# A change to a kernel

A Trainium2 kernel in raw Bass. Each change is traced through the code before it is run; then its result is given, and at the end why.

## The inputs

From the reference program:

~~~python
D_MODEL = 1024
BATCH = 1
SEQ = 512
DEPTH = 1
N_META = 16
HEAD_DIM = 64
FOX_HEADS = 8
FOX_WIDTH = FOX_HEADS * HEAD_DIM
RWKV_HEADS = 8
RWKV_WIDTH = RWKV_HEADS * HEAD_DIM
DECAY_LORA = 64
AAA_LORA = 64
GATE_LORA = 160
ATTN_BLOCK = 128
PEER_HEADS = 8
PEER_QDIM = 256
N_KEYS = 128
N_EXPERTS = N_KEYS * N_KEYS
PEER_TOPK = 16
PEER_CHUNK = 128
NORM_EPS = 1e-6
RWKV_GN_EPS = 64e-5
MASK_VALUE = -1e30
FOX_COLS = 3 * FOX_WIDTH + FOX_HEADS
RWKV_COLS = 3 * RWKV_WIDTH + DECAY_LORA + AAA_LORA + GATE_LORA
GATE_COLS = 2 * D_MODEL
IN_COLS = FOX_COLS + RWKV_COLS + GATE_COLS
kernel_name = 'fox_rwkv7_peer_hybrid_block'
_drawn_inputs = setup_inputs
def setup_inputs(seed: int = 0) -> dict:
    key = jax.random.key(seed)
    ks = iter(jax.random.split(key, 32))
    L = DEPTH
    def nrm(shape, scale):
        return scale * jax.random.normal(next(ks), shape, jnp.float32)
    def uni(shape, lo, hi):
        return jax.random.uniform(next(ks), shape, jnp.float32, lo, hi)
    return {
        'x': nrm((BATCH, SEQ, D_MODEL), 1.0),
        'meta_tokens': nrm((N_META, D_MODEL), 1.0),
        'norm1_g': 1.0 + nrm((L, D_MODEL), 0.02),
        'w_in': nrm((L, D_MODEL, IN_COLS), D_MODEL ** -0.5),
        'fox_q_norm': 1.0 + nrm((L, FOX_HEADS, HEAD_DIM), 0.02),
        'fox_k_norm': 1.0 + nrm((L, FOX_HEADS, HEAD_DIM), 0.02),
        'fox_f_bias': 4.0 + nrm((L, FOX_HEADS), 0.5),
        'rwkv_mu': uni((L, RWKV_COLS), 0.0, 1.0),
        'rwkv_w0': uni((L, RWKV_WIDTH), -6.0, -1.0),
        'rwkv_w_up': nrm((L, DECAY_LORA, RWKV_WIDTH), 0.1),
        'rwkv_a0': nrm((L, RWKV_WIDTH), 0.1),
        'rwkv_a_up': nrm((L, AAA_LORA, RWKV_WIDTH), 0.5 * AAA_LORA ** -0.5),
        'rwkv_g_up': nrm((L, GATE_LORA, RWKV_WIDTH), GATE_LORA ** -0.5),
        'rwkv_k_k': 0.85 + nrm((L, RWKV_WIDTH), 0.05),
        'rwkv_k_a': 1.0 + nrm((L, RWKV_WIDTH), 0.05),
        'rwkv_r_k': nrm((L, RWKV_HEADS, HEAD_DIM), 0.1),
        'rwkv_ln_g': 1.0 + nrm((L, RWKV_WIDTH), 0.02),
        'rwkv_ln_b': nrm((L, RWKV_WIDTH), 0.02),
        'w_branch_fox': nrm((L, FOX_WIDTH, D_MODEL), FOX_WIDTH ** -0.5),
        'w_branch_rwkv': nrm((L, RWKV_WIDTH, D_MODEL), RWKV_WIDTH ** -0.5),
        'w_out': nrm((L, D_MODEL, D_MODEL), D_MODEL ** -0.5),
        'norm2_g': 1.0 + nrm((L, D_MODEL), 0.02),
        'peer_w_q': nrm((L, D_MODEL, PEER_HEADS * PEER_QDIM), D_MODEL ** -0.5),
        'peer_sub_k1': nrm((L, N_KEYS, PEER_QDIM // 2), (PEER_QDIM // 2) ** -0.5),
        'peer_sub_k2': nrm((L, N_KEYS, PEER_QDIM // 2), (PEER_QDIM // 2) ** -0.5),
        'peer_u': nrm((L, N_EXPERTS, D_MODEL), D_MODEL ** -0.5),
        'peer_v': nrm((L, N_EXPERTS, D_MODEL), 0.5),
    }
def setup_inputs(seed=0):
    import zlib
    import numpy as np
    out = dict(_drawn_inputs(seed))
    spreads = {}
    factors = {'fox_q_norm': 5.257, 'fox_k_norm': 5.183, 'rwkv_ln_g': 2.832, 'rwkv_ln_b': 2.907}
    for name, (base, spread) in spreads.items():
        noise = np.random.default_rng([zlib.crc32(name.encode()), seed]).standard_normal(out[name].shape)
        drawn = base * np.exp(spread * noise) if base else spread * noise
        out[name] = __import__('jax').numpy.asarray(drawn.astype(out[name].dtype))
    for name, factor in factors.items():
        out[name] = (out[name] * factor).astype(out[name].dtype)
    return out
~~~

## The kernel

This version passes the check below. Parts that the changes do not touch are left out, as marked.

~~~python
import itertools
from contextlib import ExitStack
import numpy as np
import concourse.bass as bass
from concourse import mybir
F32 = mybir.dt.float32
F32R = mybir.dt.float32r
BF16 = mybir.dt.bfloat16
U32 = mybir.dt.uint32
ALU = mybir.AluOpType
ACT = mybir.ActivationFunctionType
AX = mybir.AxisListType
P = 128
# ... lines 14 to 23 left out
NQ = SEQ // P
# ... lines 25 to 37 left out
FOX_IN_RECURRENCE = 6
# ... lines 39 to 50 left out
PH = 8
NK = 128
TOPK = 16
NCHUNK = 128
ND = 3
TD = ND * P
UPH = 13
USLOT = 5
GSLOT = 2
NRC = PH * UPH + 2
NCAND = 88
GBUF_R = 8
# ... lines 63 to 69 stand in the diff
    return nc.tensor.matmul(out, a[0], b[1], start=False, stop=stop)
class Chain:
    def __init__(self, eng, sem, base=0):
        self.eng, self.sem, self.base, self.n = eng, sem, base, 0
    def __call__(self, instruction):
        self.n += 1
        instruction.then_inc(self.sem, 1)
        self.eng.wait_ge(self.sem, self.base + self.n)
def projection_tensors(nc, keep, ctx):
    def sb(name, shape, dt=F32):
        keep[name] = ctx.enter_context(nc.sbuf_tensor(name, shape, dt))
    def sem(name):
        s = ctx.enter_context(nc.semaphore(name))
        keep["spent"].append(s.num)
        return s
# ... lines 85 to 89 left out
    keep["w_in"] = [sem(f"w_arrived{s}") for s in range(3)]
    for name in ("w_hi", "w_lo", "z_done", "gate_out"):
        keep[name] = sem(name)
def attention_tensors(nc, keep, ctx):
    def sb(name, shape, dt=F32):
        keep[name] = ctx.enter_context(nc.sbuf_tensor(name, shape, dt))
# ... lines 96 to 99 left out
def weight_splits(nc, d, keep):
# ... lines 101 to 105 left out
    def split_hi(act, n):
        act.wait_ge(w_in[n % 3], n // 3 * 16 + 16)
        if n >= 3:
            act.wait_ge(z_done, n - 2)
        nc.scalar.copy(wh[:, n % 3], wraw[:, n % 3]).then_inc(w_hi, 1)
    def split_lo(dve, n):
        dve.wait_ge(w_hi, n + 1)
        nc.vector.tensor_tensor(wl[:, n % 3], wraw[:, n % 3], wh[:, n % 3].bitcast(F32), ALU.subtract).then_inc(w_lo, 1)
    return load, split_hi, split_lo
def gate_tiles(nc, keep, g_ps):
# ... lines 116 to 124 left out
        mm = matmul3(nc, g_ps[:, g % 2], (wh[:, s, k], wl[:, s, k]), (xh[:, k, X], xl[:, k, X]), k == 0, k == KD - 1)
        if k == KD - 1:
            mm.then_inc(z_done, 1)
    def copy(act, g):
        act.wait_ge(z_done, NFIRST + g + 1)
        nc.scalar.copy(zG[:, g], g_ps[:, g % 2]).then_inc(gate_out, 1)
    return product, copy
def norm_and_project(nc, d, keep):
# ... lines 133 to 138 left out
    with ExitStack() as ctx:
        def sb(name, shape, dt=F32):
            return ctx.enter_context(nc.sbuf_tensor(name, shape, dt))
        def sem(name):
            s = ctx.enter_context(nc.semaphore(name))
            keep["spent"].append(s.num)
            return s
# ... lines 146 to 154 left out
        side = ctx.enter_context(nc.psum_tensor("ps_side", [P, 2, 512], F32))
        load, split_hi, split_lo = weight_splits(nc, d, keep)
# ... lines 157 to 165 left out
        def place(n):
# ... lines 167 to 345 left out
                    nc.tensor.transpose(side[:, 0, j * P:j * P + P], zv[:, m, j * P:j * P + P], keep["ident"][:])
                nc.tensor.transpose(side[0:16, 1, 0:P], zv[:, m, 512:T], keep["ident"][:]).then_inc(v_turned, 1)
# ... lines 348 to 368 left out
def fox_attention(nc, d, keep):
# ... lines 370 to 384 left out
    with ExitStack() as ctx:
        def sb(name, shape, dt=F32):
            return ctx.enter_context(nc.sbuf_tensor(name, shape, dt))
        def sem(name):
            s = ctx.enter_context(nc.semaphore(name))
            keep["spent"].append(s.num)
            return s
# ... lines 392 to 402 left out
        load, split_hi, split_lo = weight_splits(nc, d, keep)
        gate_product, gate_copy = gate_tiles(nc, keep, g_ps)
        (scores, maxed, expd, inverted, turned, pt_ready, pv_done, scaled, y_out, diffed, shifted) = (
            sem("f_" + n) for n in (
                "scores", "maxed", "expd", "inverted", "turned", "pt_ready", "pv_done", "scaled", "y_out", "diffed",
                "shifted"))
# ... lines 409 to 521 left out
                    nc.tensor.transpose(pt_ps[:, j * P:j * P + P], pr[:, b, j * P:j * P + P], keep["ident"][:])
                mm = nc.tensor.transpose(pt_ps[0:16, 512:640], pr[:, b, (i + 1) * P:(i + 1) * P + 16], keep["ident"][:])
# ... lines 524 to 529 left out
                return nc.tensor.transpose(pt_ps[:, 640:768], yf[:, i], keep["ident"][:])
# ... lines 531 to 555 left out
def rwkv_inputs(nc, d, keep):
# ... lines 557 to 559 left out
    with ExitStack() as ctx:
        def sb(name, shape, dt=F32):
            return ctx.enter_context(nc.sbuf_tensor(name, shape, dt))
        def sem(name):
            s = ctx.enter_context(nc.semaphore(name))
            keep["spent"].append(s.num)
            return s
# ... lines 567 to 578 left out
        load, split_hi, split_lo = weight_splits(nc, d, keep)
# ... lines 580 to 714 left out
def rwkv_recurrence(nc, d, keep):
# ... lines 716 to 724 left out
    with ExitStack() as ctx:
        def sb(name, shape, dt=F32):
            return ctx.enter_context(nc.sbuf_tensor(name, shape, dt))
        def sem(name):
            s = ctx.enter_context(nc.semaphore(name))
            keep["spent"].append(s.num)
            return s
# ... lines 732 to 742 left out
        off = sb("off", [P, NP4, C])
        toks = sb("toks", [P, 2, 3, NP4, HD])
        rhs = sb("rhs", [P, NP4, HD])
# ... lines 746 to 758 stand in the diff
        NSTEP = 2
        def order(scale, prepare, level, recur):
            for c in range(NCH):
# ... lines 762 to 780 left out
        @block.sync
        def _(sp):
            sp.dma_start(mgram[:], d["mgram"]).then_inc(loaded, 16)
# ... lines 784 to 794 stand in the diff
            for i in range(NGATE):
                pool.wait_ge(offs, (level_number(1 + i // 2, NLEV - 1) + i % 2) * 2 + 1)
                if i > 0:
# ... lines 798 to 801 left out
        def _(act):
            def scale(c, b):
                t = slice(c * C, c * C + C)
                if c >= 2:
                    act.wait_ge(scaled, 4 * c - 4)
                    act.wait_ge(turned, 3 * c - 3)
                nc.scalar.activation(ex[:, b, 0], L[:, :, t], ACT.Exp).then_inc(exps, 1)
                nc.scalar.activation(ex[:, b, 1], L[:, :, t], ACT.Exp, scale=-1.0).then_inc(exps, 1)
                nc.scalar.activation(ex[:, b, 2, :, 1:C], L[:, :, c * C:c * C + C - 1], ACT.Exp).then_inc(exps, 1)
                nc.scalar.copy(vt[:, b], zT[:, ZRV:ZRV + 4, t]).then_inc(exps, 1)
            def fox_copy(c, lv):
                p = fox_piece(c, lv)
                if p is not None and p % PIECES == PIECES - 1:
                    act.wait_ge(fox_done, p // PIECES + 1)
                    nc.scalar.copy(gated[:, p // PIECES], ps[:, FOX]).then_inc(fox_out, 1)
            def prepare(c, b):
                for n, (j, bank) in enumerate(TURN):
                    act.wait_ge(turned, 3 * c + n + 1)
                    x = ps[0:C, bank].rearrange("c (p e f) -> c p e f", p=NP4, e=2)
                    for e in range(2):
                        nc.scalar.copy(toks[e * HD:e * HD + C, b, j], x[:, :, e]).then_inc(tok_out, 1)
# ... lines 823 to 837 left out
        def _(dve):
# ... lines 839 to 866 left out
            def level(c, b, lv):
                n = c * NLEV + lv
                for g in range(2):
                    dve.wait_ge(offs, n * 2 + g + 1)
                    nc.vector.tensor_tensor(off[0:R, g * HP:g * HP + HP],
                                            ps[0:R, OFF[g], 0:HP * C].rearrange("p (a b) -> p a b", a=HP),
                                            mlev[0:R, lv:lv + 1].broadcast_to([R, HP, C]), ALU.mult).then_inc(off_out, 1)
                if lv in (1, 2) and c < NCH - 1:
                    scale(c + 1, 1 - b, lv - 1)
                for g in range(2):
                    dve.wait_ge(grown, n * 2 + g + 1)
                    x0 = kinds(lv)[0]
                    i = inv[0:R, b, x0:2, g * HP:g * HP + HP]
                    nc.vector.tensor_tensor(i, i, ps[0:R, 4 + g, x0 * HP * C:2 * HP * C].rearrange(
                        "p (x a b) -> p x a b", x=2 - x0, a=HP), ALU.add).then_inc(grown_out, 1)
            def recur(c, b, lv):
                if lv == 3 and c < NCH - 1:
# ... lines 884 to 889 left out
                    nc.vector.tensor_tensor(new, ps[:, 7, 0:256].rearrange("p (a b) -> p a b", a=NP4),
                                            old, ALU.add).then_inc(s_add, 1)
                    dve.wait_ge(s_add, c + 1)
                    dve.wait_ge(last_made, 1)
# ... lines 894 to 899 left out
            dve.wait_ge(started, 1)
            scale(0, 0, 0)
# ... lines 902 to 908 stand in the diff
        def _(pe):
            pe.wait_ge(started, 2)
            def heads(pairs=range(NP4)):
                return [(p, slice(e * HD, e * HD + HD), slice(e * HD, e * HD + C)) for p in pairs for e in range(2)]
            def fox_product(c, lv):
# ... lines 914 to 917 left out
                if p == 0:
                    pe.wait_ge(wb_in, 16)
# ... lines 920 to 925 left out
            def prepare(c, b):
                pe.wait_ge(scaled, 4 * c + 3)
                if c >= 1:
                    pe.wait_ge(tok_out, 6 * c)
                for p, f, t in heads():
                    mm = nc.tensor.matmul(ps[t, 0, p * 96:p * 96 + 96], bt[f, b, p], ar[f, c % 3, p], start=True, stop=True)
                mm.then_inc(gram, 1)
                pe.wait_ge(scaled, 4 * c + 4)
                for p, f, t in heads():
                    mm = nc.tensor.matmul(ps[t, 1, p * 96:p * 96 + 96], kt[f, b, p], ar[f, c % 3, p], start=True, stop=True)
                mm.then_inc(gram, 1)
# ... lines 937 to 950 left out
                        mm = nc.tensor.transpose(ps[0:C, bank, p * P:p * P + P], (kt, bt, vt)[j][:, b, p], keep["ident"][:])
# ... lines 952 to 1012 left out
def mix_and_residual(nc, d, keep):
# ... lines 1014 to 1017 left out
    LATE = range(FOX_IN_RECURRENCE, KD)
    with ExitStack() as ctx:
        def sb(name, shape, dt=F32):
            return ctx.enter_context(nc.sbuf_tensor(name, shape, dt))
        def sem(name):
            return ctx.enter_context(nc.semaphore(name))
# ... lines 1024 to 1181 left out
def second_norm(nc, d, keep):
    x2h, x2l, x2t = (keep[n] for n in ("x2h", "x2l", "x2t"))
    uraw, uh, ul, u_in, u_hi, u_lo = (keep[n] for n in ("uraw", "uh", "ul", "u_in", "u_hi", "u_lo"))
    with ExitStack() as ctx:
        def sem(name):
            return ctx.enter_context(nc.semaphore(name))
# ... lines 1188 to 1190 left out
        turned, x_hi, x_lo = (sem(n) for n in ("n_turned", "n_x_hi", "n_x_lo"))
# ... lines 1192 to 1226 left out
                    mm = nc.tensor.transpose(ps[:, k % NBANK, i * P:i * P + P], rows[:, k * P:k * P + P], keep["ident"][:])
# ... lines 1228 to 1235 left out
def ring_count(m):
    first = NRC + GSLOT if m >= NRC + GSLOT else 0
    return sum(ring_slot(n) == ring_slot(m) for n in range(first, m + 1))
def hidden_layer(nc, d, keep, sem):
    x2h, x2l, HID, h_ps, hid = (keep[n] for n in ("x2h", "x2l", "HID", "h_ps", "hid"))
# ... lines 1241 to 1250 left out
    def store(queue, m):
        queue.wait_ge(hid_out, m + 1)
        queue.dma_start(HID[m], hid[:, m % 2]).then_inc(stored[m % 2], 16)
    def split_hi(act, m):
        act.wait_ge(arrived(m), ring_count(m) * 16)
        if ring_before(m) is not None:
            act.wait_ge(u_done, ring_before(m) + 1)
        nc.scalar.copy(uh[ring_slot(m)], uraw[ring_slot(m)]).then_inc(u_hi, 1)
    def gelu(act, m):
        act.wait_ge(u_done, m + 1)
        if m >= 2:
            act.wait_ge(stored[m % 2], m // 2 * 16)
        nc.scalar.activation(hid[:, m % 2], h_ps[:, m % 2, 0:TD], ACT.Gelu).then_inc(hid_out, 1)
    def split_lo(dve, m):
        dve.wait_ge(u_hi, m + 1)
        nc.vector.tensor_tensor(ul[ring_slot(m)], uraw[ring_slot(m)], uh[ring_slot(m)].bitcast(F32),
                                ALU.subtract).then_inc(u_lo, 1)
    def product(pe, m, ks=range(KD)):
# ... lines 1269 to 1273 left out
        for k in ks:
            mm = matmul3(nc, h_ps[:, m % 2, 0:TD], (high[:, k], low[:, k]), (x2h[:, k, 0:TD], x2l[:, k, 0:TD]),
                         k == 0, k == KD - 1)
# ... lines 1277 to 1294 stand in the diff
            return ctx.enter_context(nc.sbuf_tensor("q_" + name, shape, dt))
        def sem(name):
            return ctx.enter_context(nc.semaphore("q_" + name))
        wraw, w_in = keep["q_wraw"], keep["q_w_in"]
# ... lines 1299 to 1313 left out
        codei = sb("codei", [P, NQ, TOPK], U32)
        cab = sb("cab", [P, 2, NQ, TOPK], U32)
        cabf = sb("cabf", [P, 2, NQ, TOPK])
        eq = keep["q_eq"].rearrange("p (j q k a) -> p j q k a", j=2, q=NQ, k=TOPK)
        shifted = sb("shifted", [P, NQ, TOPK])
# ... lines 1319 to 1326 stand in the diff
        s_ps = ctx.enter_context(nc.psum_tensor("qs_ps", [P, 2, 512], F32))
        for name in ("uh", "ul"):
            upper = sb(name, [P, USLOT - GSLOT, KD, P], F32R)
            keep[name] = keep[name] + [upper[:, i] for i in range(USLOT - GSLOT)]
        keep["hidden"] = load, store, split_hi, gelu, split_lo, product = hidden_layer(nc, d, keep, keep["h_sem"])
# ... lines 1332 to 1339 stand in the diff
        def _(sp):
            for m in range(PH * UPH):
                h, j = m // UPH, m % UPH
                if j in (0, 1) and h < PH - 1:
# ... lines 1344 to 1351 left out
        def _(act):
            def split_w(h, b):
# ... lines 1354 to 1356 left out
                nc.scalar.copy(wh[:, b], wraw[:, b]).then_inc(w_hi, 1)
            def copy_q(h, b):
# ... lines 1359 to 1361 left out
                nc.scalar.copy(qT[:, b], q_ps[:, b]).then_inc(q_out, 1)
            def copy_s(h):
                for b in range(2):
                    act.wait_ge(s_done, h * 2 + b + 1)
                    if h > 0:
                        act.wait_ge(found, (h - 1) * 2 + b + 1)
                    nc.scalar.copy(s[:, b], s_ps[:, b]).then_inc(s_out, 1)
            split_hi(act, 1)
            for b in range(2):
                split_w(0, b)
            act.wait_ge(keep["h2_stored"], 16 * NQ)
            for b in range(2):
                copy_q(0, b)
            copy_s(0)
            for h in range(PH):
                for j in range(UPH):
                    m = h * UPH + j
                    if h < PH - 1:
# ... lines 1380 to 1382 left out
                            copy_q(h + 1, (j - Q0 - 2) // 2)
                        if j == SCORES + 2:
                            copy_s(h + 1)
                    if j == UPH - 1:
                        act.wait_ge(shift_done, h + 1)
                        nc.scalar.activation(gates[:], shifted[:], ACT.Exp).then_inc(exp_done, 1)
                    if m >= 1:
                        gelu(act, m - 1)
                    split_hi(act, m + 2)
# ... lines 1392 to 1421 stand in the diff
            def split_w(h, b):
                dve.wait_ge(w_hi, h * 2 + b + 1)
                nc.vector.tensor_tensor(wl[:, b], wraw[:, b], wh[:, b].bitcast(F32), ALU.subtract).then_inc(w_lo, 1)
            def dot(h, k):
# ... lines 1426 to 1428 left out
                dve.wait_ge(row_in[j % GBUF_R], j // GBUF_R * 16 + 16)
                if j > 0:
                    dve.wait_ge(rows_eaten, j)
                nc.vector.tensor_tensor_reduce(dump, urows[:, j % GBUF_R], x2t[:], 1.0, 0.0, ALU.mult, ALU.add,
                                               hdot[:, j:j + 1]).then_inc(rows_eaten, 1)
            def lo(h, j):
                split_lo(dve, h * UPH + j + 2)
# ... lines 1436 to 1445 stand in the diff
                    for i in range(NQ):
                        link(nc.vector.max(top[:, b, i, 0:8], s[:, b, i]))
# ... lines 1448 to 1493 left out
                link(nc.vector.tensor_tensor(
                    eq[:].rearrange("p j q k a -> p (j q k) a"),
                    cabf[:].rearrange("p j q k -> p (j q k)").unsqueeze(2).broadcast_to([P, 2 * NQ * TOPK, TOPK]),
                    iota[:].unsqueeze(1).broadcast_to([P, 2 * NQ * TOPK, TOPK]), ALU.is_equal))
                lo(h, 12 if h == PH - 1 else 10)
                flat = eq[:].rearrange("p j q k a -> p (j q) k a")
                link(nc.vector.tensor_tensor(
# ... lines 1501 to 1512 stand in the diff
                    for k in range(3 * NQ, TOPK):
                        dot(h, k)
                        if k == TOPK - 2 and h < PH - 1:
                            lo(h, 12)
                if h < PH - 1:
# ... lines 1518 to 1521 left out
                nc.vector.tensor_tensor(picks[:, 2, :, h], gates[:],
                                        gsum[:, 1].unsqueeze(2).broadcast_to([P, NQ, TOPK]), ALU.mult).then_inc(listed, 1)
                dve.wait_ge(listed, h + 1)
# ... lines 1525 to 1527 left out
        def _(pe):
# ... lines 1529 to 1548 left out
            pe.wait_ge(keep["tables_in"], 48)
# ... lines 1550 to 1557 left out
                        if j == SCORES:
                            score(h + 1)
            for m in range(PH * UPH, NRC):
# ... lines 1561 to 1568 stand in the diff
    picksT, G, x2t, hdot, gidx = (keep[n] for n in ("picksT", "G", "x2t", "hdot", "gidx"))
    TB = 4
    NS = P // TB
    STEPS = len(ONEHOT) * NS
    QA = NK // GPARTS
# ... lines 1574 to 1580 stand in the diff
    begins = [step_of[i * KD] for i in range(REST)]
    ends = [step_of[i * KD + KD - 1] for i in range(REST)]
    dot_step = [4 + j * 7 // 4 for j in range(TOPK)]
    with ExitStack() as ctx:
        def sb(name, shape, dt=F32):
            return ctx.enter_context(nc.sbuf_tensor("g_" + name, shape, dt))
        def sem(name):
            return ctx.enter_context(nc.semaphore("g_" + name))
        iota = keep["iota128"]
        hot1, hot2 = (keep["hot"][:, i * 2 * TB * NK:(i + 1) * 2 * TB * NK].rearrange("p (b t a) -> p b t a", b=2, t=TB)
# ... lines 1591 to 1634 stand in the diff
            for n in range(STEPS):
                b = n % 2
                if n >= 2:
                    dve.wait_ge(placed, n - 1)
                nc.vector.tensor_tensor(hot2[:, b], iota[:].unsqueeze(1).broadcast_to([P, TB, NK]),
                                        picksT[:, 1, n * TB:n * TB + TB].unsqueeze(2).broadcast_to([P, TB, NK]),
                                        ALU.is_equal).then_inc(hot2_made, 1)
                for t in range(TB):
                    t1 = slice(n * TB + t, n * TB + t + 1)
                    nc.vector.tensor_scalar(hot1[:, b, t], iota[:], picksT[:, 0, t1], picksT[:, 2, t1],
                                            ALU.is_equal, ALU.mult).then_inc(hot1_made, 1)
                if n == 0:
                    split_lo(dve, NRC + 1)
                if n in begins:
                    split_lo(dve, NRC + begins.index(n) + 1)
                for j in range(TOPK):
                    if dot_step[j] == n:
                        dve.wait_ge(rows_in[j], 16)
                        nc.vector.tensor_tensor_reduce(rows[:, j], rows[:, j], x2t[:], 1.0, 0.0, ALU.mult, ALU.add,
                                                       hdot[:, LATE + j:LATE + j + 1]).then_inc(dotted, 1)
            for i in range(REST):
# ... lines 1656 to 1658 left out
        def _(pe):
# ... lines 1660 to 1665 left out
            for n in range(STEPS):
# ... lines 1667 to 1669 left out
                if n >= NBANK:
                    pe.wait_ge(staged, n - NBANK + 1)
                for j in range(TB):
                    mm = nc.tensor.matmul(ps[:, n % NBANK, j], hot2[:, n % 2, j], hot1[:, n % 2, j], start=True, stop=True)
                mm.then_inc(placed, 1)
            fill(STEPS)
        @block.scalar
        def _(act):
            split_hi(act, NRC + 1)
            for n in range(STEPS):
                tile, i = n // NS, n % NS
                if n in begins:
# ... lines 1682 to 1687 stand in the diff
                if n in ends or n == 0:
                    gelu(act, NRC + (ends.index(n) if n > 0 else 0))
                    store(act, NRC + (ends.index(n) if n > 0 else 0))
            for i in range(REST):
# ... lines 1692 to 1696 left out
def experts(nc, d, keep):
    G, HID, hdot, gidx, gates_t, kept = (keep[n] for n in ("G", "HID", "hdot", "gidx", "gates_t", "stage"))
    NB = 2 * ND
    NPICK = PH * TOPK
    VSLOT, WSLOT = 4, 3
    TS = (ND - 1) * P
    with ExitStack() as ctx:
        def sb(name, shape, dt=F32):
            return ctx.enter_context(nc.sbuf_tensor(name, shape, dt))
        def sem(name):
            return ctx.enter_context(nc.semaphore(name))
        first = keep["first"]
# ... lines 1709 to 1711 left out
        hid = [first["hid"]] + [hrest[:, i] for i in range(VSLOT - 1)]
# ... lines 1713 to 1722 left out
        v_in, g_in, hid_stored = keep["e_v_in"], keep["e_g_in"], keep["hid_stored"]
        row_in = [sem(f"e_row_arrived{b}") for b in range(GBUF_E)]
        (h2_in, acc_in, out_moved, v_hi, v_lo, w_done, w_hi, w_lo, v_done, o_done, added, rows_eaten, gelu_done,
         gated) = (sem("e_" + n) for n in (
# ... lines 1727 to 1730 left out
        def _(sp):
            for c in range(NCHUNK):
                s = c % VSLOT
                if c >= VSLOT:
                    sp.wait_ge(v_lo, c - VSLOT + 1)
# ... lines 1736 to 1751 stand in the diff
            sp.wait_ge(rows_eaten, NPICK)
            sp.dma_start(d["out"][ND * P:ND * P + P], acc_t[:]).then_inc(out_moved, 16)
            for i in range(ND):
# ... lines 1755 to 1758 left out
        def _(act):
            def split_v(c):
# ... lines 1761 to 1763 left out
                nc.scalar.copy(vh[:, c % WSLOT], vraw[c % VSLOT]).then_inc(v_hi, 1)
            split_v(0)
            for c in range(NCHUNK):
                act.wait_ge(w_done, 2 * c + 2)
                nc.scalar.copy(wh[:, c % WSLOT], hid[c % VSLOT]).then_inc(w_hi, 1)
                if c == 0:
                    nc.scalar.activation(hid_t[:], hdot[:], ACT.Gelu).then_inc(gelu_done, 1)
                if c + 1 < NCHUNK:
                    split_v(c + 1)
# ... lines 1773 to 1780 stand in the diff
                nc.gpsimd.indirect_dma_start(
                    rows[:, j % GBUF_E], None, d["v"].rearrange("c p n -> (c p) n"),
                    bass.IndirectOffsetOnAxis(ap=gidx[:, j:j + 1], axis=0)).then_inc(row_in[j % GBUF_E], 16)
        @block.vector
        def _(dve):
            def row(j):
                dve.wait_ge(row_in[j % GBUF_E], j // GBUF_E * 16 + 16)
                if j >= 1:
                    dve.wait_ge(rows_eaten, j)
# ... lines 1790 to 1792 left out
                nc.vector.scalar_tensor_tensor(out=acc_t[:], in0=rows[:, j % GBUF_E], scalar=w_t[:, j:j + 1],
                                               in1=acc_t[:], op0=ALU.mult, op1=ALU.add).then_inc(rows_eaten, 1)
            for c in range(NCHUNK):
                s, b = c % VSLOT, c % WSLOT
                dve.wait_ge(g_in[s], c // VSLOT * 32 + 32)
                nc.vector.tensor_tensor(hid[s][:, 0:TS], hid[s][:, 0:TS], gm[s], ALU.mult).then_inc(w_done, 1)
                nc.vector.tensor_tensor(hid[s][:, TS:TD], hid[s][:, TS:TD], kept[:, c], ALU.mult).then_inc(w_done, 1)
# ... lines 1800 to 1803 left out
                if c == 1:
                    dve.wait_ge(gelu_done, 1)
                    nc.vector.tensor_tensor(w_t[:], hid_t[:], gates_t[:], ALU.mult).then_inc(gated, 1)
# ... lines 1807 to 1831 left out
def build(nc, d):
    with ExitStack() as ctx:
        def sb(name, shape, dt=F32):
            return ctx.enter_context(nc.sbuf_tensor(name, shape, dt))
        keep = {"spent": []}
# ... lines 1837 to 1847 left out
        keep["G"] = nc.dram_tensor("G_scratch", (NK, NK, (ND - 1) * P), F32, kind="Internal").ap()
        keep["HID"] = nc.dram_tensor("HID_scratch", (NCHUNK, P, TD), F32, kind="Internal").ap()
# ... lines 1850 to 1861 left out
        with ExitStack() as rwkv:
            for name in ("bonus", "g"):
                keep[name] = rwkv.enter_context(nc.sbuf_tensor("r_" + name, [P, NP4, T], F32, side="right"))
            with ExitStack() as recurrence:
                for name in ("L", "kk", "ka"):
                    keep[name] = recurrence.enter_context(nc.sbuf_tensor("r_" + name, [P, NP4, T], F32, side="right"))
# ... lines 1868 to 1875 stand in the diff
                keep["yT"] = branch.enter_context(nc.sbuf_tensor("yT", [P, NP4, T], F32))
                keep["gated"] = branch.enter_context(nc.sbuf_tensor("gated", [P, KD, SEQ], F32))
                rwkv_recurrence(nc, d, keep)
            keep["wb_rwkv"] = branch.enter_context(nc.sbuf_tensor("wb_rwkv", [P, NP4, D], F32))
# ... lines 1880 to 1884 left out
        keep["hdot"] = ctx.enter_context(nc.sbuf_tensor("hdot", [P, PH * TOPK], F32))
        keep["gates_t"] = ctx.enter_context(nc.sbuf_tensor("gates_t", [P, PH * TOPK], F32))
        keep["gidx"] = ctx.enter_context(nc.sbuf_tensor("gidx", [P, PH * TOPK], U32))
        stage = ctx.enter_context(nc.sbuf_tensor("g_stage0", [P, NK, P], F32))
# ... lines 1889 to 1896 left out
        keep["hid_stored"] = [ctx.enter_context(nc.semaphore(f"hid_stored{s}")) for s in range(2)]
        keep["e_v_in"] = [ctx.enter_context(nc.semaphore(f"e_v_arrived{s}")) for s in range(4)]
        keep["e_g_in"] = [ctx.enter_context(nc.semaphore(f"e_g_arrived{s}")) for s in range(4)]
        with ExitStack() as mid:
            for name in ("x2h", "x2l"):
                keep[name] = mid.enter_context(nc.sbuf_tensor(name, [P, KD, SEQ], F32R))
            keep["iota128"] = mid.enter_context(nc.sbuf_tensor("g_iota128", [P, NK], F32))
# ... lines 1904 to 1906 left out
            keep["h_ps"] = mid.enter_context(nc.psum_tensor("h_ps", [P, 2, 512], F32))
            keep["uraw"] = keep["uraw"] + [upper[:, i] for i in range(USLOT - GSLOT)]
            keep["q_wraw"] = parts[4].rearrange("p (b k t) -> p b k t", b=2, k=KD)
            keep["h_sem"] = lambda name: mid.enter_context(nc.semaphore("h_" + name))
            keep["u_hi"], keep["u_lo"] = keep["h_sem"]("u_hi"), keep["h_sem"]("u_lo")
            keep["u_in"] = [keep["h_sem"](f"u_arrived{b}") for b in range(USLOT)]
            keep["tables_in"] = mid.enter_context(nc.semaphore("tables_in"))
            keep["q_w_in"] = [mid.enter_context(nc.semaphore(f"q_w_arrived{b}")) for b in range(2)]
# ... lines 1915 to 1919 left out
            hot = ctx.enter_context(nc.sbuf_tensor("g_hot", [P, 16 * NK], F32, side="right"))
            keep["hot"] = hot
# ... lines 1922 to 1930 stand in the diff
            gate_matrix(nc, d, keep)
        experts(nc, d, keep)
def _columns(vectors):
    return np.concatenate([v.reshape(-1, P).T for v in vectors], axis=1)
def layout(x, meta_tokens, norm1_g, w_in, fox_q_norm, fox_k_norm, fox_f_bias,
# ... lines 1936 to 1967 left out
    gram = np.concatenate([s_ < t_, s_ <= t_], axis=1).astype(np.float32)
# ... lines 1969 to 1999 left out
~~~

## The check

Each version is built for the chip and then run in the instruction-level simulator with its race detector on. The run must end, and the outputs must be finite and agree with the reference within bounds. A version can fail by a data race, a semaphore race, a deadlock, NaN or inf, wrong values, a read of memory that it has not written, or a refusal by the build. The simulator fills memory that was never written with NaN and refuses most reads of bytes that still belong to an earlier tile. The race detector takes semaphore waits and drains, with what follows from them, as order. Queue order serves between TensorE's matmuls and transposes, except in the row-tile case below; on another engine it does not order a compute instruction's write after an earlier compute instruction's read, whatever the distance. It also counts as data races, when nothing orders them, two engines on one PSUM bank and 32-partition quadrant, reads included; two matmuls from different row tiles of one tiling mode into one bank and quadrant; and two Pool instructions in which different Q7 cores both read or both write the same 16 partitions, the cores being counted from each operand's start partition. A wait on an engine's compute instruction covers its earlier compute instructions. Most reads of SBUF or PSUM bytes last written under another tensor's name are refused, padding included.

## Change 1, to the kernel above

~~~diff
--- before.py
+++ after.py
@@ -63,7 +63,7 @@
 GBUF_E = 6
 ROWS_FROM = 2
 GPARTS = 8
-ONEHOT = (2, 1)
+ONEHOT = (0, 1, 2)
 def matmul3(nc, out, a, b, start, stop):
     nc.tensor.matmul(out, a[0], b[0], start=start, stop=False)
     nc.tensor.matmul(out, a[1], b[0], start=False, stop=False)
@@ -746,13 +746,12 @@
         nu = sb("nu", [P, NP4, HD])
         last = sb("last", [P, NP4, NCH])
         ST = sb("ST", [P, 2, NP4, HD])
-        zeros = sb("zeros", [P, P])
         ps = ctx.enter_context(nc.psum_tensor("r_ps", [P, 8, 512], F32))
-        (loaded, wb_in, zeroed, started, last_made, exps, scaled, gram, masked, inv1, turned, tok_out, offs, off_out, grown, grown_out,
+        (loaded, wb_in, started, last_made, exps, scaled, gram, masked, inv1, turned, tok_out, offs, off_out, grown, grown_out,
          steps, rhs_done, rhs_out, u_done, u_out, y_done, y_out, s_done, s_add, s_out, fox_done, fox_out,
          gates_scaled) = (
              sem("k_" + n) for n in (
-                 "loaded", "wb_in", "zeroed", "started", "last_made", "exps", "scaled", "gram", "masked", "inv1", "turned", "tok_out", "offs",
+                 "loaded", "wb_in", "started", "last_made", "exps", "scaled", "gram", "masked", "inv1", "turned", "tok_out", "offs",
                  "off_out", "grown", "grown_out", "steps", "rhs_done", "rhs_out", "u_done", "u_out", "y_done", "y_out",
                  "s_done", "s_add", "s_out", "fox_done", "fox_out", "gates_scaled"))
         block = ctx.enter_context(nc.Block())
@@ -784,11 +783,6 @@
             sp.dma_start(mlev[:], d["mlev"]).then_inc(loaded, 16)
             sp.dma_start(eye8[:], d["eye8"]).then_inc(loaded, 16)
             sp.dma_start(wbf[:], d["w_branch"][:, 0]).then_inc(wb_in, 16)
-            sp.wait_ge(zeroed, 1)
-            for r in range(GPARTS):
-                a = slice(r * NK // GPARTS, (r + 1) * NK // GPARTS)
-                sp.dma_start(keep["G"][a, :, 0:P].rearrange("a b t -> b a t"),
-                             zeros[:].unsqueeze(1).broadcast_to([P, NK // GPARTS, P])).then_inc(keep["g_cleared"], 16)
         @block.gpsimd
         def _(pool):
             zG, rstd = keep["zG"], keep["rstd"]
@@ -902,7 +896,6 @@
             scale(0, 0, 1)
             nc.vector.memset(ps[32:64, 4:7], 0.0).then_inc(started, 1)
             nc.vector.memset(ST[:], 0.0).then_inc(started, 1)
-            nc.vector.memset(zeros[:], 0.0).then_inc(zeroed, 1)
             dve.wait_ge(loaded, 48)
             order(lambda c, b: None, prepare, level, recur)
         @block.tensor
@@ -1277,18 +1270,9 @@
         if ks[-1] == KD - 1:
             mm.then_inc(u_done, 1)
     return load, store, split_hi, gelu, split_lo, product
-def place_gates(nc, keep):
-    places = keep["G"].rearrange("a b (t o) -> (a b t) o", o=1)
-    def scatter(pool, j, weights):
-        if j > 0:
-            pool.wait_ge(keep["g_added"], j * 16)
-        nc.gpsimd.indirect_dma_start(
-            places, bass.IndirectOffsetOnAxis(ap=keep["place"][:, j:j + 1], axis=0), weights, None,
-            compute_op=ALU.add).then_inc(keep["g_added"], 16)
-    return scatter
 def peer_retrieval(nc, d, keep):
-    x2h, x2l, picksT, x2t, hdot, gidx, gates_t, place, last_gate = (keep[n] for n in (
-        "x2h", "x2l", "picksT", "x2t", "hdot", "gidx", "gates_t", "place", "last_gate"))
+    x2h, x2l, picksT, x2t, hdot, gidx, gates_t = (keep[n] for n in (
+        "x2h", "x2l", "picksT", "x2t", "hdot", "gidx", "gates_t"))
     Q0, Q1, SCORES = 5, 7, 9
     with ExitStack() as ctx:
         def sb(name, shape, dt=F32):
@@ -1319,8 +1303,6 @@
         gates = sb("gates", [P, NQ, TOPK])
         gsum = sb("gsum", [P, 2, NQ])
         picks = sb("picks", [P, 3, NQ, PH, TOPK])
-        expert = sb("expert", [P, NQ, TOPK])
-        token = sb("token", [P, 1])
         urows = keep["q_urows"].rearrange("p (b n) -> p b n", b=GBUF_R)
         dump = keep["q_dump"]
         q_ps = ctx.enter_context(nc.psum_tensor("q_ps", [P, 2, 512], F32))
@@ -1332,8 +1314,7 @@
         w_hi, w_lo, q_done, q_out, s_done, s_out, found, shift_done, exp_done, listed, turned, t_out, steps = (
             sem(n) for n in ("w_hi", "w_lo", "q_done", "q_out", "s_done", "s_out", "found", "shift_done",
                              "exp_done", "listed", "turned", "t_out", "steps"))
-        row_listed, rows_eaten, gates_kept, token_made = (sem(n) for n in (
-            "row_listed", "rows_eaten", "gates_kept", "token_made"))
+        row_listed, rows_eaten, gates_kept = (sem(n) for n in ("row_listed", "rows_eaten", "gates_kept"))
         row_in = [sem(f"row_arrived{b}") for b in range(GBUF_R)]
         block = ctx.enter_context(nc.Block())
         @block.sync
@@ -1392,30 +1373,20 @@
             for m in range(PH * UPH - 1, NRC):
                 gelu(act, m)
             act.wait_ge(listed, PH)
+            nc.scalar.copy(gates_t[:], picks[:, 2, ND]).then_inc(gates_kept, 1)
             act.wait_ge(turned, 3)
             for j, bank in enumerate((q_ps[:, 0], q_ps[:, 1], s_ps[:, 0])):
-                nc.scalar.copy(picksT[:, j], bank[:, 0:2 * P]).then_inc(t_out, 1)
-            nc.scalar.copy(gates_t[:], picks[:, 2, ND]).then_inc(gates_kept, 1)
-            nc.scalar.copy(last_gate[:], picks[:, 2, 0, PH - 1]).then_inc(gates_kept, 1)
+                nc.scalar.copy(picksT[:, j], bank[:, 0:TD]).then_inc(t_out, 1)
             split_hi(act, NRC)
         @block.gpsimd
         def _(pool):
-            def gather(j):
+            for j in range((PH - 1) * TOPK):
+                pool.wait_ge(row_listed, j // TOPK + 1)
                 if j >= GBUF_R:
                     pool.wait_ge(rows_eaten, j - GBUF_R + 1)
                 nc.gpsimd.indirect_dma_start(
                     urows[:, j % GBUF_R], None, d["u_rows"],
                     bass.IndirectOffsetOnAxis(ap=gidx[:, j:j + 1], axis=0)).then_inc(row_in[j % GBUF_R], 16)
-            pool.wait_ge(keep["g_cleared"], GPARTS * 16)
-            for h in range(PH - 1):
-                pool.wait_ge(row_listed, h + 1)
-                for k in range(GBUF_R):
-                    gather(h * TOPK + k)
-                pool.wait_ge(listed, h + 1)
-                for k in range(TOPK):
-                    keep["scatter"](pool, h * TOPK + k, picks[:, 2, 0, h, k:k + 1])
-                    if k + GBUF_R < TOPK:
-                        gather(h * TOPK + k + GBUF_R)
         @block.vector
         def _(dve):
             link = Chain(dve, steps)
@@ -1436,10 +1407,6 @@
             split_lo(dve, 1)
             for b in range(2):
                 split_w(0, b)
-            dve.wait_ge(keep["tables_in"], 48)
-            nc.vector.tensor_tensor_reduce(dump[:, 0:NK], keep["ident"][:], keep["iota128"][:], 1.0, 0.0, ALU.mult, ALU.add,
-                                           token[:]).then_inc(token_made, 1)
-            dve.wait_ge(token_made, 1)
             for h in range(PH):
                 for b in range(2):
                     dve.wait_ge(s_out, h * 2 + b + 1)
@@ -1501,12 +1468,9 @@
                     flat, flat, idxf[:].rearrange("p j q a -> p (j q) a").unsqueeze(2).broadcast_to([P, 2 * NQ, TOPK, TOPK]),
                     ALU.mult))
                 link(nc.vector.reduce_sum(picks[:, 0:2, :, h].rearrange("p j q k -> p (j q) k"), flat, AX.X))
-                link(nc.vector.scalar_tensor_tensor(out=expert[:], in0=picks[:, 0, :, h], scalar=float(NK),
-                                                    in1=picks[:, 1, :, h], op0=ALU.mult, op1=ALU.add))
-                picked = slice(h * TOPK, h * TOPK + TOPK)
-                link(nc.vector.scalar_tensor_tensor(out=place[:, picked], in0=expert[:, 0], scalar=float(2 * P),
-                                                    in1=token[:].broadcast_to([P, TOPK]), op0=ALU.mult, op1=ALU.add))
-                nc.vector.tensor_copy(gidx[:, picked], expert[:, ND]).then_inc(row_listed, 1)
+                nc.vector.scalar_tensor_tensor(out=gidx[:, h * TOPK:h * TOPK + TOPK], in0=picks[:, 0, ND, h],
+                                               scalar=float(NK), in1=picks[:, 1, ND, h], op0=ALU.mult,
+                                               op1=ALU.add).then_inc(row_listed, 1)
                 if h < PH - 1:
                     lo(h, 11)
                 def last_dots():
@@ -1561,8 +1525,8 @@
                 product(pe, m)
             pe.wait_ge(listed, PH)
             for j, bank in enumerate((q_ps[:, 0], q_ps[:, 1], s_ps[:, 0])):
-                for n, i in enumerate(ONEHOT):
-                    mm = nc.tensor.transpose(bank[:, n * P:n * P + P],
+                for i in range(ND):
+                    mm = nc.tensor.transpose(bank[:, i * P:i * P + P],
                                              picks[:, j, i].rearrange("p h k -> p (h k)"), keep["ident"][:])
                 mm.then_inc(turned, 1)
 def gate_matrix(nc, d, keep):
@@ -1574,7 +1538,7 @@
     NBANK = 4
     LATE = (PH - 1) * TOPK
     REST = NCHUNK - NRC
-    FILL = ((3, 3, 2), (2, 1, 1, 1))
+    FILL = ((2, 1), (2, 2, 1), (2, 2))
     quota = [FILL[n // NS][n % len(FILL[n // NS])] for n in range(STEPS)]
     step_of = [-1] * KD + [n for n in range(STEPS) for _ in range(quota[n])]
     step_of = (step_of + [STEPS] * (REST * KD))[0:REST * KD]
@@ -1591,44 +1555,43 @@
                       for i in range(2))
         first = keep["first"]
         second = sb("stage", [P, NK, P])
-        stage = (keep["stage"], second)
+        stage = (keep["stage"], second, keep["stage"])
         rows = second[:].rearrange("p (j a) t -> p j (a t)", j=TOPK)
         ps = ctx.enter_context(nc.psum_tensor("g_ps", [P, NBANK, TB, NK], F32))
         load, store, split_hi, gelu, split_lo, product = keep["hidden"]
         hot1_made, hot2_made, placed, staged, dotted = (sem(n) for n in (
             "hot1_made", "hot2_made", "placed", "staged", "dotted"))
         rows_in = [sem(f"rows_arrived{b}") for b in range(TOPK)]
+        g_stored = [sem(f"stage_stored{b}") for b in range(2)]
         block = ctx.enter_context(nc.Block())
         @block.sync
         def _(sp):
-            sp.wait_ge(staged, STEPS)
-            for r in range(GPARTS):
-                a = slice(r * QA, (r + 1) * QA)
-                sp.dma_start(G[a, :, P:2 * P].rearrange("a b t -> b a t"), second[:, a]).then_inc(keep["g_part"][r], 16)
-                if r == 0:
-                    sp.dma_start(first["v"], d["v"][0]).then_inc(keep["e_v_in"][0], 16)
-                    sp.wait_ge(keep["hid_stored"][0], 16)
-                    sp.dma_start(first["hid"], keep["HID"][0]).then_inc(keep["e_g_in"][0], 16)
-            sp.wait_ge(keep["g_added"], PH * TOPK * 16)
-            sp.wait_ge(keep["g_part"][0], 16)
+            for tile in range(ND - 1):
+                sp.wait_ge(staged, NS * (tile + 1))
+                for r in range(GPARTS):
+                    a = slice(r * QA, (r + 1) * QA)
+                    sp.dma_start(G[a, :, tile * P:tile * P + P].rearrange("a b t -> b a t"),
+                                 stage[tile][:, a]).then_inc(g_stored[tile], 16)
+            for tile in range(ND - 1):
+                sp.wait_ge(g_stored[tile], GPARTS * 16)
+            sp.wait_ge(placed, STEPS)
+            sp.dma_start(first["v"], d["v"][0]).then_inc(keep["e_v_in"][0], 16)
             sp.dma_start(first["g"], G[0]).then_inc(keep["e_g_in"][0], 16)
+            sp.wait_ge(keep["hid_stored"][0], 16)
+            sp.dma_start(first["hid"], keep["HID"][0]).then_inc(keep["e_g_in"][0], 16)
         @block.gpsimd
         def _(pool):
             def gather(j):
                 nc.gpsimd.indirect_dma_start(
                     rows[:, j], None, d["u_rows"],
                     bass.IndirectOffsetOnAxis(ap=gidx[:, LATE + j:LATE + j + 1], axis=0)).then_inc(rows_in[j], 16)
-            gathers, scatters = iter(range(TOPK)), iter(range(TOPK))
+            gathers = iter(range(TOPK))
             for j in itertools.islice(gathers, 2):
                 gather(j)
             for m in range(NRC + GSLOT, NCHUNK):
                 load(pool, m)
                 for j in itertools.islice(gathers, 3):
                     gather(j)
-                if m >= NRC + GSLOT + 5:
-                    for k in itertools.islice(scatters, 2):
-                        keep["scatter"](pool, LATE + k, keep["last_gate"][:, k:k + 1])
-            pool.wait_ge(keep["g_added"], PH * TOPK * 16)
         @block.vector
         def _(dve):
             split_lo(dve, NRC)
@@ -1682,6 +1645,8 @@
                     split_hi(act, NRC + begins.index(n) + 1)
                 if tile == 1 and i == 0:
                     act.wait_ge(dotted, TOPK)
+                if tile == 2 and i == 0:
+                    act.wait_ge(g_stored[0], GPARTS * 16)
                 act.wait_ge(placed, n + 1)
                 nc.scalar.copy(stage[tile][:, :, i * TB:i * TB + TB].rearrange("p a t -> p t a"),
                                ps[:, n % NBANK]).then_inc(staged, 1)
@@ -1736,16 +1701,12 @@
                     sp.wait_ge(w_lo, c - VSLOT + 1)
                 if c >= 1:
                     sp.dma_start(vraw[s], d["v"][c]).then_inc(v_in[s], 16)
-                    if c % (NCHUNK // GPARTS) == 0:
-                        sp.wait_ge(keep["g_part"][c // (NCHUNK // GPARTS)], 16)
                     sp.dma_start(gm[s], G[c]).then_inc(g_in[s], 16)
                     if c == VSLOT:
                         for b in range(2):
                             sp.wait_ge(hid_stored[b], NCHUNK // 2 * 16)
                     sp.dma_start(hid[s], HID[c]).then_inc(g_in[s], 16)
                 if c == VSLOT - 1:
-                    for r in range(GPARTS):
-                        sp.wait_ge(keep["g_part"][r], 16)
                     sp.dma_start(acc_t[:], keep["H2"][:, ND]).then_inc(acc_in, 16)
                 if c == NCHUNK - 2:
                     sp.dma_start(h2[:], keep["H2"][:, 0:ND]).then_inc(h2_in, 16)
@@ -1773,8 +1734,6 @@
         @block.gpsimd
         def _(pool):
             pool.wait_ge(v_hi, 2)
-            for r in range(GPARTS):
-                pool.wait_ge(keep["g_part"][r], 16)
             for j in range(NPICK):
                 if j >= GBUF_E:
                     pool.wait_ge(rows_eaten, j - GBUF_E + 1)
@@ -1868,8 +1827,6 @@
                 rwkv_inputs(nc, d, keep)
                 projected.close()
                 keep["x2t"] = ctx.enter_context(nc.sbuf_tensor("x2t", [P, D], F32))
-                keep["g_cleared"], keep["g_added"] = (ctx.enter_context(nc.semaphore(n)) for n in ("g_cleared", "g_added"))
-                keep["g_part"] = [ctx.enter_context(nc.semaphore(f"g_part{r}")) for r in range(GPARTS)]
                 keep["h2_stored"] = ctx.enter_context(nc.semaphore("h2_stored"))
                 branch = ctx.enter_context(ExitStack())
                 keep["wb_fox"] = branch.enter_context(nc.sbuf_tensor("wb_fox", [P, NP4, D], F32))
@@ -1922,9 +1879,6 @@
             keep["first"] = {"v": hot[:, 0:D], "g": hot[:, D:D + (ND - 1) * P],
                              "hid": hot[:, D + (ND - 1) * P:D + (2 * ND - 1) * P]}
             keep["picksT"] = mid.enter_context(nc.sbuf_tensor("picksT", [P, 3, len(ONEHOT) * P], F32, side="right"))
-            keep["place"] = mid.enter_context(nc.sbuf_tensor("g_place", [P, PH * TOPK], U32, side="right"))
-            keep["last_gate"] = mid.enter_context(nc.sbuf_tensor("g_last_gate", [P, TOPK], F32, side="right"))
-            keep["scatter"] = place_gates(nc, keep)
             keep["hid"] = mid.enter_context(nc.sbuf_tensor("h_hid", [P, 2, TD], F32, side="right"))
             peer_retrieval(nc, d, keep)
             queries.close()
~~~

### Trace

1. The hunks in order.
 - `ONEHOT` becomes (0, 1, 2), so `STEPS` and the width of `picksT` grow.
 - `zeros`, `zeroed` and the clearing stores to `G[..., 0:P]` leave `rwkv_recurrence`.
 - `place_gates`, `expert`, `token`, `place` and `last_gate` leave, and `gidx` is written directly.
 - The ScalarE tail copies `gates_t` first, then 384 columns of each bank. The Pool loop becomes 112 plain gathers.
 - PE transposes three tiles per bank.
 - `FILL` gets three tuples.
 - `stage` gets a third entry, the same tensor as entry 0, and `g_stored` is new. SP stores both tiles from the stages.
 - ScalarE gains a wait on `g_stored[0]`.
 - `experts` loses its `g_part` waits, and `build` loses the matching names.

2. Sizes. `PH` = 8 and `UPH` = 13 give `NRC` = 8·13 + 2 = 106, so `REST` = 128 − 106 = 22. `NS` = 128/4 = 32 and `STEPS` = 96. `KD` is D/P = 1024/128 = 8.

3. Does `picksT` hold the right tokens? The transposes write columns i·128 for i = 0, 1, 2, at most 384 fp32 columns (1536 bytes) in a 2 KiB bank. ScalarE waits `turned` ≥ 3 and copies 0:TD = 384 into a `[P, 3, 384]` tensor. Step n reads `n * TB`; n = 95 reads 380..383. The tiles are 0, 1, 2 in order and every column is written.

4. Is `gidx` right? The expression picks0·128 + picks1 on tile `ND` = 3 goes into 16 U32 columns from fp32 inputs in SBUF on VectorE, at most 16383, which is exact in fp32. Its increment `row_listed` reaches h + 1, and the gather of j waits j//16 + 1: j = 0 waits 1, j = 50 waits 4, j = 111 waits 7. Reuse of a row slot waits `rows_eaten` ≥ j − 7. Ordered.

5. Does anything still need the removed zeros? The stores now write every column 0..255 of G, tile 0 at 0:128 and tile 1 at 128:256, in 8 slices of 16 keys. No accumulate remains, so no clear is needed.

6. Is the first stage overwritten while it is stored? `stage[0]` and `stage[2]` are one tensor. SP waits `staged` ≥ 32, then issues 8 stores incrementing `g_stored[0]` by 16 each. ScalarE at n = 64 waits for 8·16 = 128, the full count, which the Trainium skill's DMA page makes the sign that everything has landed. `second` is taken at n = 32 only after `dotted` ≥ 16; the last dot step is 4 + 15·7//4 = 30, so the gathered rows are finished. Closed.

7. Is `first` safe inside `hot`? `first["v"]`, `first["g"]` and `first["hid"]` cover columns 0..1663 of `hot`, which hold the one-hots. SP waits both `g_stored` at 128 and `placed` ≥ 96, the last matmul. It then reads G[0] after both tiles have landed. These waits also stand ahead of the later G reads on SP, which replaces `g_part`.

8. The quotas run by hand. Tile 0 uses (2, 1): n = 0 gives 2, n = 1 gives 1; 16 pairs give 48. Tile 1 uses (2, 2, 1) indexed by n % 3 from n = 32 (32 % 3 = 2): 1, 2, 2, ...; ten cycles give 50, then n = 62 gives 1 and n = 63 gives 2, total 53. Tile 2 uses (2, 2): 64. The sum is 165. `step_of` has 8 entries of −1, then 165 real steps (indices 8..172), then 96 for indices 173..175.

9. What do `begins` and `ends` become? `begins[0]` = −1 and `begins[1]` = `step_of[8]` = 0. A middle one, `begins[11]`, is index 88, quota unit 80: 80 − 48 = 32 units into tile 1, a step between 32 and 63. The last, `begins[21]`, is index 168, quota unit 160: 160 − 101 = 59 units into tile 2, at two per step, so step 64 + 29 = 93. `ends[21]` is index 175, which is 96.

10. Is a begin at 93 harmless? The loop on ScalarE has `if n in begins:` and directly under it `split_hi(act, NRC + begins.index(n) + 1)`. At n = 0 the index is 1, giving chunk 108; chunk 107 was split before the loop. So begin i always splits chunk 107 + i. At n = 93 the index is 21 and the call is `split_hi(act, 128)`. Chunks end at 127. VectorE likewise calls `split_lo(dve, 128)`. No printed guard stands in either loop or in either helper.

11. Did the earlier constants do this? The old quotas were (3, 3, 2) giving 86 and (2, 1, 1, 1) giving 40, total 126. With the first 8, indices up to 133 had real steps; the last begin in the loop was i = 16 (index 128), splitting chunk 123, and begins 17..21 were 64, outside `range(64)`. So chunk 128 was never requested there.

12. Can `split_hi(act, 128)` finish? Its first line is `act.wait_ge(arrived(m), ring_count(m) * 16)`. For m = 128, `ring_count` counts members of the slot from `first` = 108 through 128, including 128 itself. The Pool loads are `for m in range(NRC + GSLOT, NCHUNK)`, 108..127. The slot thus gets one load fewer than the count, 16 short. The bodies of `arrived` and `ring_slot` are left out, but the count is exact for the loaded chunks and no printed line adds a load for 128. The wait stays unmet.

13. What stops with it? ScalarE stands at n = 93 before its `staged` increment for that step, so `staged` stays at 93. SP has stored both tiles by then, but VectorE waits `u_hi` ≥ 129 in `split_lo(dve, 128)` at n = 93 before its dots and further one-hots. It has made the one-hots of n = 93 and none beyond, so PE cannot reach `placed` = 96, and SP waits on that for ever. The block cannot end.

14. Weighing. Stage reuse, G stores, `hot` reuse and the shortened Pool loop close by their waits. The split of a 129th chunk occurs on every schedule and leaves ScalarE on a wait that no load can satisfy. The forecast is a hang in `gate_matrix`; the reservation is only the unseen body of `arrived`.

Verdict before the run: it deadlocks (chance of passing: 6 in 100).

### Result

The version deadlocked.

~~~text
DeadlockException: Deadlock detected!
simulate(): machine quiescent with 16 timeline(s) still parked — deadlock:
  Core 0: ACT is stuck at I-17439 (EventSemaphore, just before kernel.py:1251): h_ug_arrived1 (Sem2
~~~

## Trying a fix

Step 10, with step 12's wait: ACT, stuck at I-17439 near `kernel.py:1251`, likely awaits chunk 128 on `h_ug_arrived1`; the message is cut at "Sem2". The new `FILL` sets it off. Repair: no begin may split beyond chunk 127. Guarding both `begins` tests keeps the quotas.

~~~diff
--- before.py
+++ after.py
@@ -1609,5 +1609,5 @@
                 if n == 0:
                     split_lo(dve, NRC + 1)
-                if n in begins:
+                if n in begins[0:REST - 1]:
                     split_lo(dve, NRC + begins.index(n) + 1)
                 for j in range(TOPK):
@@ -1642,5 +1642,5 @@
             for n in range(STEPS):
                 tile, i = n // NS, n % NS
-                if n in begins:
+                if n in begins[0:REST - 1]:
                     split_hi(act, NRC + begins.index(n) + 1)
                 if tile == 1 and i == 0:
~~~

With `REST` = 22 the slice drops only `begins[21]` = 93; the last split is now chunk 127, at `begins[20]`. Both engines drop the same call, so `u_hi` and `u_lo` end at 128. `ends[21]` stays 96 and the products are unchanged. The unseen tail loops likely skip a begin below `STEPS`, as they already must for earlier chunks. The main risk is a race in the last steps or in `experts`, which the hang hid. Chance of passing: 85 in 100.

The patched version passed the check.

The pass confirms that dropping `begins[21]` from both loops ends the hang, and that no further fault shows in the check; the patched version was not run on a chip. It cures the fault: the request for a chunk past 127 is gone, and the new quotas and three tiles stay. It gives up nothing and adds no order. That the tail loops skip a begin below `STEPS` was a guess at left-out lines.

## Why change 1 failed

The deciding rule comes from the code: a wait for more than the sum of all the increments that will be issued is never met, whatever the schedule. Before the change, 126 units left `begins[17]` to `begins[21]` at 64, outside the loop's 64 steps, so neither unguarded `begins` test ever asked for chunk 128.

A chip would hang too; the Trainium skill's page on debugging hangs names unsatisfiable semaphore waits as a usual cause (not run).

The trace in hindsight. The forecast was right. Steps 10 and 12 decided it.

One slip, in step 13: VectorE stops "before its dots". By 4 + 15·7//4 the last dot falls at n = 30, so none remains at 93; only the further one-hots are cut off.

The recounts of steps 8, 9 and 11 hold: 165 units, `begins[21]` at 93, and the old 126 with chunk 123 as the last one split inside the loop.

Step 12 rested on the left-out bodies of `arrived` and `ring_slot`. The failing run bears its reading out, and the patched version, which differs only in the two `begins` tests, passes.

To carry over. When a change alters the quotas or step count of a schedule that prefetches the next item at each begin, compute the last begin. If it now falls inside the loop, check that the item it requests exists and that enough increments exist for its wait.
